# A change to a kernel

A Trainium2 kernel in Tile for eight cores. Each change is traced through the code before it is run; then its result is given, and at the end why.

## The inputs

From the reference program:

~~~python
D_MODEL = 1024
BATCH = 1
SEQ = 512
DEPTH = 1
DEC_BATCH = 1
DEC_SEQ = 256
PAST_LEN = 128
HEAD_DIM = 64
A_Q_HEADS = 8
A_KV_HEADS = 2
A_GROUP = A_Q_HEADS // A_KV_HEADS
B_WINDOWS = (128, 512, 2048)
B_DILATIONS = (1, 4, 16)
B_N_GROUPS = len(B_WINDOWS)
B_HEADS_PER_GROUP = 4
B_HEADS = B_N_GROUPS * B_HEADS_PER_GROUP
D_FF = 4 * D_MODEL
GRID_W = 64
AXIAL_THETA = 10000.0
PARTIAL_THETA = 500000.0
PARTIAL_ROPE_DIM = HEAD_DIM // 4
Q_BLOCK = 128
EPS = 1e-6
A_Q_W = A_Q_HEADS * HEAD_DIM
A_KV_W = A_KV_HEADS * HEAD_DIM
B_W = B_HEADS * HEAD_DIM
B_OUT_W = B_HEADS_PER_GROUP * HEAD_DIM
IN_SPLITS = (A_Q_W, A_KV_W, A_KV_W, B_W, B_W, B_W, D_MODEL, D_MODEL)
IN_W = sum(IN_SPLITS)
kernel_name = "hybrid_axial_gqa_dilated_encoder"
_drawn_inputs = setup_float32
def setup_float32(seed: int = 0) -> dict:
    key = jax.random.key(0)
    ks = jax.random.split(key, 13)
    f32 = jnp.float32
    def w(k, shape, fan_in):
        return jax.random.normal(k, shape, f32) * (fan_in ** -0.5)
    def gain(k, shape):
        return 1.0 + 0.02 * jax.random.normal(k, shape, f32)
    return {
        "x_prompt": jax.random.normal(ks[0], (BATCH, SEQ, D_MODEL), f32),
        "x_sample": jax.random.normal(ks[1], (DEC_BATCH, DEC_SEQ, D_MODEL), f32),
        "w_in": w(ks[2], (DEPTH, D_MODEL, IN_W), D_MODEL),
        "w_a_out": w(ks[3], (DEPTH, A_Q_W, D_MODEL), A_Q_W),
        "w_b_out": w(ks[4], (DEPTH, B_OUT_W, D_MODEL), B_OUT_W),
        "w_out": w(ks[5], (DEPTH, D_MODEL, D_MODEL), D_MODEL),
        "g_mix": gain(ks[6], (DEPTH, D_MODEL)),
        "q_gain": gain(ks[7], (DEPTH, HEAD_DIM)),
        "k_gain": gain(ks[8], (DEPTH, HEAD_DIM)),
        "g_mlp": gain(ks[9], (DEPTH, D_MODEL)),
        "w_up": w(ks[10], (DEPTH, D_MODEL, D_FF), D_MODEL),
        "w_down": w(ks[11], (DEPTH, D_FF, D_MODEL), D_FF),
        "g_final": gain(ks[12], (D_MODEL,)),
    }
def setup_float32(seed=0):
    import zlib
    import numpy as np
    out = dict(_drawn_inputs(seed))
    spreads = {}
    factors = {'g_mix': 8.0, 'q_gain': 8.0, 'k_gain': 8.0, 'g_mlp': 9.121, 'g_final': 8.251}
    for name, (base, spread) in spreads.items():
        noise = np.random.default_rng([zlib.crc32(name.encode()), seed]).standard_normal(out[name].shape)
        drawn = base * np.exp(spread * noise) if base else spread * noise
        out[name] = __import__('jax').numpy.asarray(drawn.astype(out[name].dtype))
    for name, factor in factors.items():
        out[name] = (out[name] * factor).astype(out[name].dtype)
    return out
def setup_inputs():
    return {k: jnp.asarray(v).astype(jnp.bfloat16) for k, v in setup_float32(0).items()}
~~~

## The kernel

This version passes the check below. Parts that the changes do not touch are left out, as marked.

~~~python
import numpy as np
import ml_dtypes
import concourse.bass as bass
import concourse.tile as tile
from concourse import mybir
G8 = [list(range(8))]
BF = mybir.dt.bfloat16
F16 = mybir.dt.float16
F32 = mybir.dt.float32
ALU = mybir.AluOpType
AF = mybir.ActivationFunctionType
AX = mybir.AxisListType
EPS = 1e-6
NEG = -1.0e30
OWN = (0, 1, 4)
OTH = (2, 3, 5)
# ... lines 17 to 19 left out
def _tile_pos(tau, h):
    p = np.arange(128)
    hh = h if tau in OWN else 1 - h
# ... lines 23 to 25 left out
def _tables():
    tab = np.zeros((2, 128, 6, 160), np.float16)
    fa = 10000.0 ** (-(np.arange(16) * 2.0) / 32)
    fb = 500000.0 ** (-(np.arange(8) * 2.0) / 16)
    for h in range(2):
        for i, tau in enumerate(OWN + OTH):
# ... lines 32 to 35 left out
            ang = np.concatenate([ar, ar, ac, ac], 1)
            ab = np.concatenate([ab, ab], 1)
            tab[h, :, i] = np.concatenate([np.cos(ang), np.sin(ang), np.cos(ab), np.sin(ab)], 1)
    return tab
def _masks():
    m = np.zeros((2, 128, 16, 128), np.float32)
    def win(q, k, half, dil):
        d = q[:, None] - k[None, :]
        return (np.abs(d) <= half) & (d % dil == 0)
    for h in range(2):
        oks = []
        for tau in OWN:
            q = _tile_pos(tau, h)
            kts = (0, 1, 2, 3) if tau < 4 else (4, 5)
            oks += [win(q, _tile_pos(kt, h), 64, 1) for kt in kts]
            oks += [win(q, q, 256, 4), win(q, q, 1024, 16)]
# ... lines 52 to 67 stand in the diff
    j = pid_s & 3
    h = (pid_s >> 2) & 1
    oh = 1 - h
    j1 = (pid_s >> 1) & 1
    j0 = pid_s & 1
    h_act = (nc.scalar.partition_id() >> 2) & 1
    h_dve = (nc.vector.partition_id() >> 2) & 1
    eye = np.eye(128, dtype=np.float32)
    tab_d = nc.inline_tensor(_tables(), name="rope_tab")
    msk_d = nc.inline_tensor(_masks(), name="att_mask")
    idb_d = nc.inline_tensor(eye.astype(ml_dtypes.bfloat16), name="ident_b")
    idh_d = nc.inline_tensor(eye.astype(np.float16), name="ident_h")
    sel_d = nc.inline_tensor(_sel(), name="sel_c")
    pair_d = nc.inline_tensor(_pair(), name="pair_c")
    w_in = ins["w_in"][0]
    xp = ins["x_prompt"][0]
    xs = ins["x_sample"][0]
    with tc.sbuf_pool(name="sb", bufs=1) as sb, tc.psum_pool(name="pt", bufs=2) as pt, tc.psum_pool(name="pm", bufs=3) as pm, \
            tc.sbuf_pool(name="wk", bufs=2) as wk, tc.sbuf_pool(name="ov", bufs=1) as ovl:
        def T(shape, dt, name):
            return sb.tile(shape, dt, name=name)
        def O(shape, dt, name, offset):
            return ovl.tile(shape, dt, name=name, offset=offset)
        def MM():
            return pm.tile([128, 2, 512], F32, name="mm")
        ident = T([128, 128], BF, "ident")
        identh = T([128, 128], F16, "identh")
        masks = T([128, 16, 128], BF, "masks")
        tab = T([128, 6, 160], F16, "tab")
# ... lines 97 to 116 stand in the diff
        wg = T([128, 8, 256], BF, "wg")
        wgs = T([128, 8, 256], F16, "wgs")
        wa = T([128, 4, 1024], BF, "wa")
        wb = T([128, 2, 1024], BF, "wb")
        wo = T([128, 8, 1024], BF, "wo")
        wu = T([128, 8, 512], BF, "wu")
        wd = T([128, 4, 1024], BF, "wd")
        xp4 = xp.rearrange("(a f) d -> f a d", f=4)
        xs4 = xs.rearrange("(a f) d -> f a d", f=4)
        S = nc.sync
        def ld_x(tau):
            hh = h if tau in OWN else oh
            if tau >= 4:
                for c1 in range(2):
                    S.dma_start(out=x_t[tau][c1 * 64:(c1 + 1) * 64, :], in_=xs4[bass.ds(2 * hh + c1, 1)].rearrange("o a d -> (o a) d"))
# ... lines 132 to 161 stand in the diff
        S.dma_start(out=x_own[0:64, :], in_=xo_src.rearrange("b f a d -> (b f a) d"))
        xo_src = xs.rearrange("(b a f) d -> b f a d", b=2, f=4)[bass.ds(j0, 1)][:, bass.ds(2 * h + j1, 1)]
        S.dma_start(out=x_own[64:96, :], in_=xo_src.rearrange("b f a d -> (b f a) d"))
        S.dma_start(out=gmlp[:], in_=ins["g_mlp"][0].rearrange("(k p) -> p k", p=128))
        wov = ins["w_out"][0].rearrange("(k p) c -> p k c", p=128)
        for c in range(2):
            S.dma_start(out=wo[:, 4 * c:4 * c + 4, :], in_=wov[:, 4 * c:4 * c + 4, :])
# ... lines 169 to 193 stand in the diff
        def xpose(tau):
            i = (OWN + OTH).index(tau)
            tp = pt.tile([128, 8, 128], BF, name="tp")
            for k in range(8):
                nc.tensor.transpose(tp[:, k, :], x_t[tau][:, k * 128:(k + 1) * 128], ident[:])
            if i % 2:
                nc.scalar.activation(xT[:, :, tau, :], tp[:], AF.Copy)
            else:
# ... lines 202 to 317 stand in the diff
            tau = OWN[i]
            k0, nk = (0, 4) if i < 2 else (4, 2)
            w = nk * 128
            nb = nk + 2
            msk = masks[:, 6 * i:6 * i + nb, :]
            sa = MM()
            for hd in range(2):
                nc.tensor.matmul(sa[:, hd, 0:w], QX[0:64, i, hd, :], KT[0:64, k0:k0 + nk, :].rearrange("p t c -> p (t c)"), start=True, stop=True)
            nma = wk.tile([128, 2], F32, name="nma")
            nc.vector.tensor_reduce(nma[:], sa[:, :, 0:w], axis=AX.X, op=ALU.max, negate=True)
            dg = wk.tile([128, 2, 128], BF, name="dg")
            for hd in range(2):
                nc.vector.tensor_scalar(dg[:, hd, :], ident[:], nma[:, hd:hd + 1], None, ALU.mult)
            sbt = MM()
            sf = sbt[:].rearrange("p a b -> p (a b)")
            nc.tensor.matmul(sf[:, 0:w], ident[:], msk[:, 0:nk, :].rearrange("p t c -> p (t c)"), start=True, stop=False, skip_group_check=True)
            nc.tensor.matmul(sf[:, 0:w], QX[64:128, i, 0, :], KT[64:128, k0:k0 + nk, :].rearrange("p t c -> p (t c)"), start=False, stop=True, skip_group_check=True)
            for g in range(2):
                c0 = w + 128 * g
                nc.tensor.matmul(sf[:, c0:c0 + 128], ident[:], msk[:, nk + g, :], start=True, stop=False, skip_group_check=True)
# ... lines 338 to 341 left out
            nc.vector.tensor_scalar(mk[:, 0:nb, :], msk, nmb[:], None, ALU.add)
            st = MM()
            for b in range(nk // 2):
                nc.tensor.matmul(st[:, b, :], onesb[:], dg[:].rearrange("p a c -> p (a c)").unsqueeze(1).to_broadcast([128, 2, 256]), start=True, stop=False, skip_group_check=True)
                for e in range(2):
                    nc.tensor.matmul(st[:, b, e * 256:e * 256 + 256], KT[0:64, k0 + 2 * b + e, :], QX[0:64, i, 0:2, :].rearrange("p a c -> p (a c)"), start=False, stop=e == 1, skip_group_check=True)
            PA = wk.tile([128, 4, 2, 128], BF, name="PA")
            nc.scalar.activation(PA[:, 0:nk].rearrange("p a b c -> p (a b c)"), st[:].rearrange("p a b -> p (a b)")[:, 0:nk * 256], AF.Exp, scale=0.125)
            st2 = MM()
            s2 = st2[:].rearrange("p a b -> p (a b)")
            for b in range(nb):
                if b < nk:
                    kap, qap = KT[64:128, k0 + b, :], QX[64:128, i, 0, :]
                else:
                    kap, qap = QX[64:128, i, 3 + b - nk, :], QX[64:128, i, 1 + b - nk, :]
                nc.tensor.matmul(s2[:, b * 128:b * 128 + 128], mk[:, b, :], ident[:], start=True, stop=False, skip_group_check=True)
                nc.tensor.matmul(s2[:, b * 128:b * 128 + 128], kap, qap, start=False, stop=True, skip_group_check=True)
            PB = wk.tile([128, 6, 128], BF, name="PB")
            nc.scalar.activation(PB[:, 0:nb].rearrange("p a c -> p (a c)"), s2[:, 0:nb * 128], AF.Exp, scale=0.125)
# ... lines 361 to 369 stand in the diff
            nc.vector.reciprocal(rd[:], ov[:, :, 64:65].rearrange("p a o -> p (a o)"))
            on = wk.tile([128, 3, 64], BF, name="on")
            nc.vector.scalar_tensor_tensor(on[:], ov[:, :, 0:64], 0.5, rd[:].unsqueeze(2).to_broadcast([128, 3, 64]), ALU.mult, ALU.mult)
            to = pt.tile([128, 8, 128], BF, name="tp")
            nc.tensor.transpose(to[:, 0, :], on[:, 0:2, :].rearrange("p a d -> p (a d)"), ident[:])
            nc.tensor.transpose(to[0:64, 1, :], on[:, 2, :], ident[:])
            ns, f0, fw = (2, 0, 64) if i < 2 else (4, 64, 32)
            for sd, src, P in ((sendA, to[:, 0, :], 128), (sendB, to[0:64, 1, :], 64)):
                for dup in range(2):
                    b0 = 4 * dup + (2 * i if i < 2 else 0)
                    dst = sd[:, b0:b0 + ns, f0:f0 + fw]
                    sv = src.rearrange("p (s f) -> p s f", f=fw)
                    if dup:
# ... lines 383 to 390 stand in the diff
            (rs,) = cc.sems
            n1 = cc.remote_dma_broadcast_einops(recvA[:], sendA[:], remote_sem=rs, rearrange="R p S f -> S p R f")
            n2 = cc.remote_dma_broadcast_einops(recvB[:], sendB[:], remote_sem=rs, rearrange="R p S f -> S p R f")
            cc.wait_inc(rs, n1 + n2, acquire=[recvA[:], recvB[:]])
        oA = T([128, 4, 96], BF, "oA")
        oB = T([128, 2, 96], BF, "oB")
        nc.vector.tensor_copy(oA[:], recvA[:, bass.ds(4 * h_dve, 4), :])
        rB = recvB[:].rearrange("p (a b) f -> p a b f", b=2)
        for e in range(2):
            nc.vector.tensor_copy(oB[64 * e:64 * e + 64], rB[:, bass.ds(2 * h_dve, 2), e, :])
        mixT = T([128, 8, 96], BF, "mixT")
        for b in range(2):
            yab = MM()
            for mm in range(4):
                m = 4 * b + mm
                for k in range(4):
                    nc.tensor.matmul(yab[:, 0, mm * 96:mm * 96 + 96], wa[:, k, m * 128:(m + 1) * 128], oA[:, k, :], start=k == 0, stop=k == 3)
            for mm in range(4):
# ... lines 409 to 416 stand in the diff
        x1g = T([128, 8, 96], BF, "x1g")
# ... lines 418 to 429 stand in the diff
                cc.wait_inc(cc.sems[b], n1, acquire=[x1F[b][:]])
        xn = MM()
        x1x = O([96, 4, 257], F32, "x1x", 19456)
        s1 = wk.tile([96, 1], F32, name="s1")
        for n in range(2):
            for k in range(8):
                nc.tensor.matmul(xn[0:96, n, :], mixT[:, k, :], wo[:, k, n * 512:(n + 1) * 512], start=k == 0, stop=False)
            nc.tensor.matmul(xn[0:96, n, :], ident[0:96, 0:96], x_own[:, n * 512:(n + 1) * 512], start=False, stop=True)
        nc.scalar.activation(x1x[:, :, 0:256], xn[0:96].rearrange("p a (b c) -> p (a b) c", c=256), AF.Copy)
        junk = wk.tile([128, 1024], BF, name="junk")
        nc.scalar.activation(junk[0:96], xn[0:96].rearrange("p a b -> p (a b)"), AF.Square, accum_out=s1[:])
        ms = wk.tile([96, 1], F32, name="ms")
        nc.vector.tensor_scalar(ms[:], s1[:], 1.0 / 1024, EPS, ALU.mult, ALU.add)
# ... lines 443 to 462 stand in the diff
            nc.vector.tensor_tensor(uP[:, m].rearrange("p t r a -> p r t a"), rl[:].rearrange("p (r t a) -> p r t a", t=4, a=16), up[m // 2][:, m % 2, :].rearrange("p (r t a) -> p r t a", t=4, a=16), ALU.mult)
        for m2 in range(2):
            rl = wk.tile([128, 512], F32, name="rl")
            nc.scalar.activation(rl[:], up[2][:, m2, :], AF.Relu)
# ... lines 467 to 514 stand in the diff
~~~

## The check

Each version is built for the chip and then run in the instruction-level simulator with its race detector on. The run must end, and the outputs must be finite and agree with the reference within bounds. A version can fail by a data race, a semaphore race, a deadlock, NaN or inf, wrong values, a read of memory that it has not written, or a refusal by the build. The simulator fills memory that was never written with NaN and refuses most reads of bytes that still belong to an earlier tile. Tile gives a tile its slot at its first write; tiles of one tag take their slots in the order in which the code first writes them, while other ready work may be reordered; a deadlock over slots is found when the kernel is built.

## Change 1, to the kernel above

~~~diff
--- before.py
+++ after.py
@@ -52,16 +52,14 @@
         m[h] = np.where(np.stack(oks, 1), 0.0, NEG)
     return m.astype(ml_dtypes.bfloat16)
 def _sel():
-    s = np.zeros((128, 4, 64), np.float32)
+    s = np.zeros((128, 2, 32), np.float32)
     for p in range(128):
-        for t in range(4):
+        for t in range(2):
             s[p, t, 16 * t + p % 16] = 1.0
     return s.astype(ml_dtypes.bfloat16)
 def _pair():
     p = np.arange(128)
-    a = (p[:, None] % 64 == p[None] % 64)
-    b = (p[:, None] % 32 == p[None] % 32)
-    return np.stack([a, b], 1).astype(np.float32)
+    return (p[:, None] % 32 == p[None] % 32).astype(np.float32)
 def kernel(tc, ins, outs):
     nc = tc.nc
     pid_s = nc.sync.partition_id()
@@ -97,20 +95,16 @@
         gmix = T([128, 8], BF, "gmix")
         gmlp = T([128, 8], BF, "gmlp")
         qkg = T([128, 3, 64], BF, "qkg")
-        sel = T([128, 4, 64], BF, "sel")
-        pair = T([128, 2, 128], F32, "pair")
-        gfP = T([128, 512], BF, "gfP")
-        gfS = T([128, 256], BF, "gfS")
+        sel = T([128, 2, 32], BF, "sel")
+        pair = T([128, 128], F32, "pair")
+        gf = T([128, 256], BF, "gf")
         wq = O([128, 8, 832], BF, "wq", 0)
         wqs = O([128, 8, 832], F16, "wqs", 13312)
         x_t = [O([128, 1024], BF, f"x{i}", 26624 + 2048 * i) for i in range(6)]
         xT = O([128, 8, 6, 128], BF, "xT", 38912)
-        ysP = O([128, 4, 1024], BF, "ysP", 0)
-        ysS = O([128, 2, 1024], BF, "ysS", 8192)
-        yrP = O([128, 4, 1024], BF, "yrP", 26624)
-        yrS = O([128, 2, 1024], BF, "yrS", 34816)
-        finP = O([128, 8, 512], BF, "finP", 38912)
-        finS = O([128, 8, 256], BF, "finS", 47104)
+        ys = [O([128, 2, 1024], BF, f"ys{g}", 4096 * g) for g in range(3)]
+        yr = [O([128, 2, 1024], BF, f"yr{g}", 26624 + 4096 * g) for g in range(3)]
+        fin = [O([128, 8, 256], BF, f"fin{g}", 38912 + 4096 * g) for g in range(3)]
         uP = O([128, 4, 4, 8, 16], BF, "uP", 13312)
         uS = O([128, 4, 2, 8, 16], BF, "uS", 17408)
         x_own = T([96, 1024], BF, "x_own")
@@ -132,30 +126,37 @@
             else:
                 S.dma_start(out=x_t[tau][:], in_=xp4[bass.ds(2 * hh + tau % 2, 1)].rearrange("o a d -> (o a) d"))
         wv = w_in.rearrange("(k p) c -> p k c", p=128)
+        wv4 = w_in.rearrange("(k p) (g c) -> p k g c", p=128, c=256)
         def ld_w(k0, k1):
             def seg(slot, n, col):
                 S.dma_start(out=wq[:, k0:k1, 64 * slot:64 * slot + n], in_=wv[:, k0:k1, bass.ds(col, n)])
-            seg(2, 128, 128 * j)
-            seg(4, 64, 512 + 64 * j1)
-            seg(5, 64, 640 + 64 * j1)
-            for slot, base in ((6, 2304), (0, 2304 + 256), (1, 2304 + 512), (7, 1536), (8, 1536 + 256), (9, 1536 + 512), (10, 768), (11, 768 + 256), (12, 768 + 512)):
-                seg(slot, 64, base + 64 * j)
+            def seg3(slot, g0, g1):
+                for k in range(k0, k1):
+                    S.dma_start(out=wq[:, k, 64 * slot:64 * (slot + g1 - g0)].rearrange("p (g c) -> p g c", c=64), in_=wv4[:, k, g0:g1, bass.ds(64 * j, 64)])
+            seg(0, 128, 128 * j)
+            seg(2, 64, 512 + 64 * j1)
+            seg(3, 64, 640 + 64 * j1)
+            seg(4, 64, 2304 + 64 * j)
+            seg3(5, 6, 9)
+            seg3(8, 3, 6)
+            seg3(11, 10, 12)
         nc.scalar.dma_start(out=ident[:], in_=idb_d[:, :])
         nc.scalar.dma_start(out=gmix[:], in_=ins["g_mix"][0].rearrange("(k p) -> p k", p=128))
         nc.scalar.dma_start(out=identh[:], in_=idh_d[:, :])
         ld_x(0)
+        ld_w(0, 2)
         ld_x(1)
-        ld_w(0, 4)
+        ld_w(2, 5)
         ld_x(4)
-        ld_w(4, 8)
+        ld_w(5, 8)
+        S.dma_start(out=tab[:], in_=tab_d[bass.ds(h, 1)].rearrange("o p t c -> (o p) t c"))
+        for i, g in enumerate(("q_gain", "q_gain", "k_gain")):
+            nc.scalar.dma_start(out=qkg[:, i, :], in_=ins[g][0].partition_broadcast(128))
         for tau in OTH:
             ld_x(tau)
+        S.dma_start(out=masks[:], in_=msk_d[bass.ds(h, 1)].rearrange("o p t c -> (o p) t c"))
         S.dma_start(out=wg[:, :, 0:128], in_=wv[:, :, bass.ds(3072 + 128 * pid_s, 128)])
         S.dma_start(out=wg[:, :, 128:256], in_=wv[:, :, bass.ds(4096 + 128 * pid_s, 128)])
-        S.dma_start(out=tab[:], in_=tab_d[bass.ds(h, 1)].rearrange("o p t c -> (o p) t c"))
-        for i, g in enumerate(("q_gain", "q_gain", "k_gain")):
-            S.dma_start(out=qkg[:, i, :], in_=ins[g][0].partition_broadcast(128))
-        S.dma_start(out=masks[:], in_=msk_d[bass.ds(h, 1)].rearrange("o p t c -> (o p) t c"))
         S.dma_start(out=wa[:], in_=ins["w_a_out"][0].rearrange("(k p) c -> p k c", p=128))
         S.dma_start(out=wb[:], in_=ins["w_b_out"][0].rearrange("(k p) c -> p k c", p=128))
         xo_src = xp.rearrange("(b a f) d -> b f a d", b=2, f=4)[bass.ds(j0, 1)][:, bass.ds(2 * h + j1, 1)]
@@ -169,25 +170,23 @@
         S.dma_start(out=wu[:], in_=ins["w_up"][0].rearrange("(k p) c -> p k c", p=128))
         S.dma_start(out=wd[:], in_=ins["w_down"][0].rearrange("(k p) c -> p k c", p=128))
         S.dma_start(out=sel[:], in_=sel_d[:, :, :])
-        S.dma_start(out=pair[:], in_=pair_d[:, :, :])
-        for c in range(2):
-            S.dma_start(out=gfP[c * 64:c * 64 + 64, :], in_=ins["g_final"][c * 512:c * 512 + 512].partition_broadcast(64))
+        S.dma_start(out=pair[:], in_=pair_d[:, :])
         for c in range(4):
-            S.dma_start(out=gfS[c * 32:c * 32 + 32, :], in_=ins["g_final"][c * 256:c * 256 + 256].partition_broadcast(32))
+            S.dma_start(out=gf[c * 32:c * 32 + 32, :], in_=ins["g_final"][c * 256:c * 256 + 256].partition_broadcast(32))
         mhalf = T([128, 16], F32, "mhalf")
         nc.gpsimd.memset(mhalf[:], -0.5)
         onesb = T([128, 128], BF, "onesb")
         nc.gpsimd.memset(onesb[:], 1.0)
-        onesf = T([128, 128], F32, "onesf")
-        nc.gpsimd.memset(onesf[:], 1.0)
-        V = T([128, 6, 4, 65], BF, "V")
-        nc.gpsimd.memset(V[:, :, :, 64:65], 1.0)
+        zf = T([128, 3, 13, 66], F16, "zf")
+        nc.gpsimd.memset(zf[:, :, :, 64:65], 1.0)
+        zx = T([128, 3, 4, 66], F16, "zx")
+        nc.gpsimd.memset(zx[:, :, :, 64:65], 1.0)
         KT = T([128, 6, 128], F16, "KT")
         QX = T([128, 3, 5, 128], F16, "QX")
         def rstd(ss, n, P, scale, name):
             t = wk.tile([P, n], F32, name=name + "_m")
             nc.vector.tensor_scalar(t[:], ss, scale, EPS, ALU.mult, ALU.add)
-            r = T([P, n], F32, name + "_r")
+            r = wk.tile([P, n], F32, name=name + "_r")
             nc.gpsimd.tensor_tensor(r[:], t[:], mhalf[0:P, 0:n], ALU.pow)
             return r
         ssq = T([128, 6], F32, "ssq")
@@ -202,116 +201,107 @@
                 nc.vector.tensor_copy(xT[:, :, tau, :], tp[:])
             junk = wk.tile([128, 1024], BF, name="junk")
             nc.scalar.activation(junk[:], x_t[tau][:], AF.Square, accum_out=ssq[:, i:i + 1])
-        for tau in OWN:
-            xpose(tau)
+        def scale_w(k0, k1):
+            for k in range(k0, k1):
+                nc.vector.tensor_scalar(wqs[:, k, :], wq[:, k, :], gmix[:, k:k + 1], None, ALU.mult)
+        zo = [MM() for _ in range(3)]
+        def qkv(i, k0, k1):
+            for k in range(k0, k1):
+                nc.tensor.matmul(zo[i][:, 0, 0:384], xT[:, k, OWN[i], :], wqs[:, k, 0:384], start=k == 0, stop=k == 7)
+                nc.tensor.matmul(zo[i][:, 1, 0:448], xT[:, k, OWN[i], :], wqs[:, k, 384:832], start=k == 0, stop=k == 7)
+        xpose(0)
+        scale_w(0, 2)
+        qkv(0, 0, 2)
+        xpose(1)
+        qkv(1, 0, 2)
+        scale_w(2, 5)
+        qkv(0, 2, 5)
+        qkv(1, 2, 5)
+        xpose(4)
+        qkv(2, 0, 5)
         r_own = rstd(ssq[:, 0:3], 3, 128, 1.0 / 1024, "rown")
-        for k in range(8):
-            nc.vector.tensor_scalar(wqs[:, k, :], wq[:, k, :], gmix[:, k:k + 1], None, ALU.mult)
-        qko = T([128, 3, 9, 64], F16, "qko")
-        qkx = T([128, 3, 2, 64], F16, "qkx")
-        def rope_norm(z_a, z_b, dst_a, dst_b, nh, nb, ti, name):
-            n = 3 * nh
-            zr_ = z_a.rearrange("p t a d -> p (t a) d")
-            sq4 = wk.tile([128, 3, nh, 64], F32, name="sq" + name, bufs=1)
-            sq = sq4[:].rearrange("p t a d -> p (t a) d")
-            nc.vector.tensor_tensor(sq, zr_, zr_, ALU.mult)
-            s3 = wk.tile([128, n], F32, name="s3" + name)
-            nc.vector.tensor_reduce(s3[:], sq, axis=AX.X, op=ALU.add)
-            rq = rstd(s3[:], n, 128, 1.0 / 64, "rq" + name)
-            zg = wk.tile([128, 3, nh, 64], F32, name="zg" + name, bufs=1)
-            nc.gpsimd.tensor_tensor(zg[:], z_a, qkg[:, 3 - nh:3, :].unsqueeze(1).to_broadcast([128, 3, nh, 64]), ALU.mult)
-            qn = zg
-            nc.vector.tensor_tensor(qn[:].rearrange("p t a d -> p (t a) d"), zg[:].rearrange("p t a d -> p (t a) d"), rq[:].unsqueeze(2).to_broadcast([128, n, 64]), ALU.mult)
-            t1 = wk.tile([128, 3, nh, 64], F32, name="sq" + name, bufs=1)
-            t2 = wk.tile([128, 3, nh, 64], F32, name="t2" + name, bufs=1)
-            nc.vector.tensor_tensor(t1[:], qn[:], tab[:, ti:ti + 3, 0:64].unsqueeze(2).to_broadcast([128, 3, nh, 64]), ALU.mult)
-            nc.vector.tensor_tensor(t2[:], qn[:], tab[:, ti:ti + 3, 64:128].unsqueeze(2).to_broadcast([128, 3, nh, 64]), ALU.mult)
-            def hv(ap, half, w):
-                return ap.rearrange("p t a (b s e) -> p t (a b) s e", s=2, e=w)[:, :, :, half, :]
-            nc.vector.tensor_tensor(hv(dst_a, 0, 16), hv(t1[:], 0, 16), hv(t2[:], 1, 16), ALU.subtract)
-            nc.vector.tensor_tensor(hv(dst_a, 1, 16), hv(t1[:], 1, 16), hv(t2[:], 0, 16), ALU.add)
-            u1 = wk.tile([128, 3, nb, 16], F32, name="u1" + name, bufs=1)
-            u2 = wk.tile([128, 3, nb, 16], F32, name="u2" + name, bufs=1)
-            nc.vector.tensor_tensor(u1[:], z_b, tab[:, ti:ti + 3, 128:144].unsqueeze(2).to_broadcast([128, 3, nb, 16]), ALU.mult)
-            nc.vector.tensor_tensor(u2[:], z_b, tab[:, ti:ti + 3, 144:160].unsqueeze(2).to_broadcast([128, 3, nb, 16]), ALU.mult)
-            nc.vector.tensor_tensor(dst_b[:, :, :, 0:8], u1[:, :, :, 0:8], u2[:, :, :, 8:16], ALU.subtract)
-            nc.vector.tensor_tensor(dst_b[:, :, :, 8:16], u1[:, :, :, 8:16], u2[:, :, :, 0:8], ALU.add)
-        zo = [MM() for _ in range(3)]
-        for kh in range(2):
-            for i, tau in enumerate(OWN):
-                for k in range(4 * kh, 4 * kh + 4):
-                    nc.tensor.matmul(zo[i][:, 0, 0:448], xT[:, k, tau, :], wqs[:, k, 0:448], start=k == 0, stop=k == 7)
-                    nc.tensor.matmul(zo[i][:, 1, 0:384], xT[:, k, tau, :], wqs[:, k, 448:832], start=k == 0, stop=k == 7)
-        zao = wk.tile([128, 3, 3, 64], F32, name="zao", bufs=1)
-        zbo = wk.tile([128, 3, 6, 16], F32, name="zbo", bufs=1)
-        for i, tau in enumerate(OWN):
-            z0, r = zo[i], r_own[:, i:i + 1]
-            h0 = z0[:, 0, 0:448].rearrange("p (a d) -> p a d", d=64)
-            h1 = z0[:, 1, 0:384].rearrange("p (a d) -> p a d", d=64)
-            nc.scalar.activation(zao[:, i], h0[:, 2:5, :], AF.Copy, scale=r)
-            nc.scalar.activation(zbo[:, i], h1[:, :, 0:16], AF.Copy, scale=r)
-            nc.scalar.activation(qko[:, i, 3:9, 16:64], h1[:, :, 16:64], AF.Copy, scale=r)
-            nc.vector.tensor_scalar(V[:, tau, 0:2, 0:64], h0[:, 0:2, :], r, None, ALU.mult)
-            nc.vector.tensor_scalar(V[:, tau, 2:4, 0:64], h0[:, 5:7, :], r, None, ALU.mult)
+        scale_w(5, 8)
+        tg_o = T([128, 3, 2, 3, 64], F16, "tg_o")
+        tg_x = T([128, 3, 2, 64], F16, "tg_x")
+        tcs = tab[:, :, 0:128].rearrange("p t (s d) -> p t s d", d=64)
+        for i in range(3):
+            nc.gpsimd.tensor_tensor(tg_o[:, i], tcs[:, i].unsqueeze(2).to_broadcast([128, 2, 3, 64]), qkg[:].unsqueeze(1).to_broadcast([128, 2, 3, 64]), ALU.mult)
+        for i in range(3):
+            nc.gpsimd.tensor_tensor(tg_x[:, i], tcs[:, 3 + i], qkg[:, 2:3, :].to_broadcast([128, 2, 64]), ALU.mult)
+        def lohi(ap, s, e):
+            return ap.rearrange("p a (b s e) -> p (a b) s e", s=2, e=e)[:, :, s, :]
+        def rope_own(i):
+            tau = OWN[i]
+            z, r = zo[i], r_own[:, i:i + 1]
+            zi = zf[:, i]
+            nc.vector.tensor_scalar(zi[:, 0:6, 0:64], z[:, 0, 0:384].rearrange("p (a d) -> p a d", d=64), r, None, ALU.mult)
+            nc.scalar.activation(zi[:, 6:13, 0:64], z[:, 1, 0:448].rearrange("p (a d) -> p a d", d=64), AF.Copy, scale=r)
+            sq = wk.tile([128, 3, 64], F32, name="sq")
+            nc.vector.tensor_tensor(sq[:], zi[:, 0:3, 0:64], zi[:, 0:3, 0:64], ALU.mult)
+            s3 = wk.tile([128, 3], F32, name="s3")
+            nc.vector.tensor_reduce(s3[:], sq[:], axis=AX.X, op=ALU.add)
+            rq = rstd(s3[:], 3, 128, 1.0 / 64, "rq")
+            t12 = wk.tile([128, 2, 3, 64], F16, name="t12")
+            nc.vector.tensor_tensor(t12[:], zi[:, 0:3, 0:64].unsqueeze(1).to_broadcast([128, 2, 3, 64]), tg_o[:, i], ALU.mult)
+            c = wk.tile([128, 3, 64], F16, name="c")
+            nc.vector.tensor_tensor(lohi(c[:], 0, 16), lohi(t12[:, 0], 0, 16), lohi(t12[:, 1], 1, 16), ALU.subtract)
+            nc.vector.tensor_tensor(lohi(c[:], 1, 16), lohi(t12[:, 0], 1, 16), lohi(t12[:, 1], 0, 16), ALU.add)
+            u12 = wk.tile([128, 2, 6, 16], F16, name="u12")
+            tb = tab[:, i, 128:160].rearrange("p (s d) -> p s d", s=2)
+            nc.vector.tensor_tensor(u12[:], zi[:, 5:11, 0:16].unsqueeze(1).to_broadcast([128, 2, 6, 16]), tb.unsqueeze(2).to_broadcast([128, 2, 6, 16]), ALU.mult)
+            nc.vector.tensor_tensor(zi[:, 5:11, 0:8], u12[:, 0, :, 0:8], u12[:, 1, :, 8:16], ALU.subtract)
+            nc.vector.tensor_tensor(zi[:, 5:11, 8:16], u12[:, 0, :, 8:16], u12[:, 1, :, 0:8], ALU.add)
+            qn = wk.tile([128, 3, 64], F16, name="qn")
+            nc.vector.tensor_tensor(qn[:], c[:], rq[:].unsqueeze(2).to_broadcast([128, 3, 64]), ALU.mult)
+            tq = pt.tile([128, 8, 128], F16, name="tp")
+            for n, sl in enumerate((5, 8, 9, 10, 6, 7)):
+                nc.tensor.transpose(tq[64:128, n, :], zi[:, sl, 0:64], identh[:])
+            for n, sl in enumerate((2, 0, 1)):
+                nc.tensor.transpose(tq[0:64, n, :], qn[:, sl, :], identh[:])
+            nc.vector.tensor_copy(KT[:, tau, :], tq[:, 0, :])
+            nc.scalar.activation(QX[64:128, i, 2:5], tq[64:128, 3:6, :], AF.Copy)
+            nc.vector.tensor_copy(QX[:, i, 0:2], tq[:, 1:3, :])
+        for i in range(3):
+            qkv(i, 5, 8)
+            rope_own(i)
         for tau in OTH:
             xpose(tau)
         r_oth = rstd(ssq[:, 3:6], 3, 128, 1.0 / 1024, "roth")
-        rope_norm(zao[:], zbo[:], qko[:, :, 0:3, :], qko[:, :, 3:9, :], 3, 6, 0, "o")
-        zax = wk.tile([128, 3, 1, 64], F32, name="zax", bufs=1)
-        zbx = wk.tile([128, 3, 1, 16], F32, name="zbx", bufs=1)
         zz = [MM(), MM()]
         for i, tau in enumerate(OTH):
             z0 = zz[i // 2][:, i % 2, 0:256]
             for k in range(8):
-                nc.tensor.matmul(z0, xT[:, k, tau, :], wqs[:, k, 256:512], start=k == 0, stop=k == 7)
-            r = r_oth[:, i:i + 1]
-            hh = z0.rearrange("p (a d) -> p a d", d=64)
-            nc.scalar.activation(zax[:, i, 0, :], hh[:, 0, :], AF.Copy, scale=r)
-            nc.scalar.activation(zbx[:, i, 0, :], hh[:, 3, 0:16], AF.Copy, scale=r)
-            nc.scalar.activation(qkx[:, i, 1, 16:64], hh[:, 3, 16:64], AF.Copy, scale=r)
-            nc.vector.tensor_scalar(V[:, tau, 2:4, 0:64], hh[:, 1:3, :], r, None, ALU.mult)
-        rope_norm(zax[:], zbx[:], qkx[:, :, 0:1, :], qkx[:, :, 1:2, :], 1, 1, 3, "x")
-        for k in range(8):
-            nc.vector.tensor_scalar(wgs[:, k, :], wg[:, k, :], gmix[:, k:k + 1], None, ALU.mult)
-        rb = MM()
-        for i, tau in enumerate(OWN + OTH):
-            r = (r_own if i < 3 else r_oth)[:, i % 3:i % 3 + 1]
-            dr = wk.tile([128, 128], F32, name="dr")
-            nc.vector.tensor_scalar(dr[:], ident[:], r, None, ALU.mult)
-            nc.tensor.matmul(rb[:, tau // 4, (tau % 4) * 128:(tau % 4) * 128 + 128], onesf[:], dr[:], start=True, stop=True)
-        rbc = T([128, 768], F32, "rbc")
-        nc.scalar.activation(rbc[:, 0:512], rb[:, 0, :], AF.Copy)
-        nc.scalar.activation(rbc[:, 512:768], rb[:, 1, 0:256], AF.Copy)
-        tgs = T([128, 8, 2, 96], BF, "tgs")
-        tgr = T([128, 8, 2, 96], BF, "tgr")
-        for m in range(2):
-            g = MM()
-            for k in range(8):
-                nc.tensor.matmul(g[:, 0, :], wgs[:, k, m * 128:m * 128 + 128], xT[:, k, 0:4, :].rearrange("p t c -> p (t c)"), start=k == 0, stop=k == 7)
-                nc.tensor.matmul(g[:, 1, 0:256], wgs[:, k, m * 128:m * 128 + 128], xT[:, k, 4:6, :].rearrange("p t c -> p (t c)"), start=k == 0, stop=k == 7)
-            zr = wk.tile([128, 8, 96], F32, name="zr")
-            nc.vector.tensor_tensor(zr[:, :, 0:64], g[:, 0, :].rearrange("p (s f) -> p s f", f=64), rbc[:, 0:512].rearrange("p (s f) -> p s f", f=64), ALU.mult)
-            nc.vector.tensor_tensor(zr[:, :, 64:96], g[:, 1, 0:256].rearrange("p (s f) -> p s f", f=32), rbc[:, 512:768].rearrange("p (s f) -> p s f", f=32), ALU.mult)
-            nc.scalar.activation(tgs[:, bass.ds(4 * h_act, 4), m, :], zr[:, 0:4, :], AF.Tanh, scale=0.5)
-            nc.scalar.activation(tgs[:, bass.ds(4 - 4 * h_act, 4), m, :], zr[:, 4:8, :], AF.Tanh, scale=0.5)
-        with tc.collective(replica_groups=G8, shared_outs=[tgr[:]], sems=1, stream="g") as cc:
-            (rs,) = cc.sems
-            n1 = cc.remote_dma_broadcast_einops(tgr[:].rearrange("p s m f -> p s (m f)"), tgs[:].rearrange("p s m f -> p s (m f)"), remote_sem=rs, rearrange="R p S f -> S p R f")
-            cc.wait_inc(rs, n1, acquire=[tgr[:]])
-        for i, tau in enumerate(OWN):
-            tq = pt.tile([128, 8, 128], F16, name="tp")
-            for n, sl in enumerate((2, 0, 1)):
-                nc.tensor.transpose(tq[0:64, n, :], qko[:, i, sl, :], identh[:])
-            for n, sl in enumerate((3, 6, 7, 8, 4, 5)):
-                nc.tensor.transpose(tq[64:128, n, :], qko[:, i, sl, :], identh[:])
-            nc.scalar.activation(KT[:, tau, :], tq[:, 0, :], AF.Copy)
-            nc.vector.tensor_copy(QX[:, i, 0:2], tq[:, 1:3, :])
-            nc.vector.tensor_copy(QX[64:128, i, 2:5], tq[64:128, 3:6, :])
+                nc.tensor.matmul(z0, xT[:, k, tau, :], wqs[:, k, 128:384], start=k == 0, stop=k == 7)
+            nc.scalar.activation(zx[:, i, :, 0:64], z0.rearrange("p (a d) -> p a d", d=64), AF.Copy, scale=r_oth[:, i:i + 1])
+        sq = wk.tile([128, 3, 64], F32, name="sq")
+        nc.vector.tensor_tensor(sq[:], zx[:, :, 0, 0:64], zx[:, :, 0, 0:64], ALU.mult)
+        s3 = wk.tile([128, 3], F32, name="s3")
+        nc.vector.tensor_reduce(s3[:], sq[:], axis=AX.X, op=ALU.add)
+        rq = rstd(s3[:], 3, 128, 1.0 / 64, "rq")
+        t12 = wk.tile([128, 3, 2, 64], F16, name="t12")
+        nc.vector.tensor_tensor(t12[:], zx[:, :, 0:1, 0:64].to_broadcast([128, 3, 2, 64]), tg_x[:], ALU.mult)
+        c = wk.tile([128, 3, 64], F16, name="c")
+        def hv(ap, s):
+            return ap.rearrange("p t (b s e) -> p t b s e", s=2, e=16)[:, :, :, s, :]
+        nc.vector.tensor_tensor(hv(c[:], 0), hv(t12[:, :, 0], 0), hv(t12[:, :, 1], 1), ALU.subtract)
+        nc.vector.tensor_tensor(hv(c[:], 1), hv(t12[:, :, 0], 1), hv(t12[:, :, 1], 0), ALU.add)
+        u12 = wk.tile([128, 3, 2, 16], F16, name="u12")
+        nc.vector.tensor_tensor(u12[:], zx[:, :, 3:4, 0:16].to_broadcast([128, 3, 2, 16]), tab[:, 3:6, 128:160].rearrange("p t (s d) -> p t s d", s=2), ALU.mult)
+        nc.vector.tensor_tensor(zx[:, :, 3, 0:8], u12[:, :, 0, 0:8], u12[:, :, 1, 8:16], ALU.subtract)
+        nc.vector.tensor_tensor(zx[:, :, 3, 8:16], u12[:, :, 0, 8:16], u12[:, :, 1, 0:8], ALU.add)
+        qn = wk.tile([128, 3, 64], F16, name="qn")
+        nc.vector.tensor_tensor(qn[:], c[:], rq[:].unsqueeze(2).to_broadcast([128, 3, 64]), ALU.mult)
         tq = pt.tile([128, 8, 128], F16, name="tp")
-        for i, tau in enumerate(OTH):
-            nc.tensor.transpose(tq[:, i, :], qkx[:, i, :, :], identh[:])
-        nc.scalar.activation(KT[:, 2:4, :], tq[:, 0:2, :], AF.Copy)
+        for i in range(3):
+            nc.tensor.transpose(tq[64:128, i, :], zx[:, i, 3, 0:64], identh[:])
+        for i in range(3):
+            nc.tensor.transpose(tq[0:64, i, :], qn[:, i, :], identh[:])
+        nc.vector.tensor_copy(KT[:, 2:4, :], tq[:, 0:2, :])
         nc.scalar.activation(KT[:, 5, :], tq[:, 2, :], AF.Copy)
+        def val(tau, which):
+            if tau in OWN:
+                return zf[:, OWN.index(tau), (3, 4, 11, 12)[which], 0:65]
+            return zx[:, OTH.index(tau), 1 + which, 0:65]
         sendA = T([128, 8, 96], BF, "sendA")
         sendB = T([64, 8, 96], BF, "sendB")
         def attn(i):
@@ -361,9 +351,9 @@
             o = pt.tile([128, 512], F32, name="tp")
             for hd in range(2):
                 for b in range(nk):
-                    nc.tensor.matmul(o[:, hd * 65:hd * 65 + 65], PA[:, b, hd, :], V[:, k0 + b, 2, :], start=b == 0, stop=b == nk - 1)
+                    nc.tensor.matmul(o[:, hd * 65:hd * 65 + 65], PA[:, b, hd, :], val(k0 + b, 0), start=b == 0, stop=b == nk - 1)
             for b in range(nb):
-                vap = V[:, k0 + b, 3, :] if b < nk else V[:, tau, b - nk, :]
+                vap = val(k0 + b, 1) if b < nk else val(tau, 2 + b - nk)
                 nc.tensor.matmul(o[:, 130:195], PB[:, b, :], vap, start=b == 0, stop=b == nb - 1)
             ov = o[:, 0:195].rearrange("p (a d) -> p a d", d=65)
             rd = wk.tile([128, 3], F32, name="rd")
@@ -383,8 +373,42 @@
                         nc.scalar.activation(dst, sv, AF.Copy)
                     else:
                         nc.vector.tensor_copy(dst, sv)
-        for i in range(3):
-            attn(i)
+        for k in range(8):
+            nc.gpsimd.tensor_scalar(wgs[:, k, :], wg[:, k, :], gmix[:, k:k + 1], None, ALU.mult)
+        rbc = T([128, 768], F32, "rbc")
+        tgs = T([128, 8, 2, 96], BF, "tgs")
+        tgr = T([128, 8, 2, 96], BF, "tgr")
+        def gate_r():
+            rb = MM()
+            for i, tau in enumerate(OWN + OTH):
+                r = (r_own if i < 3 else r_oth)[:, i % 3:i % 3 + 1]
+                dh = wk.tile([128, 2, 128], BF, name="dh")
+                nc.vector.tensor_scalar(dh[:, 0], ident[:], r, None, ALU.mult)
+                nc.vector.scalar_tensor_tensor(dh[:, 1], ident[:], r, dh[:, 0], ALU.mult, ALU.subtract)
+                for e in range(2):
+                    nc.tensor.matmul(rb[:, tau // 4, (tau % 4) * 128:(tau % 4) * 128 + 128], onesb[:], dh[:, e], start=e == 0, stop=e == 1)
+            nc.scalar.activation(rbc[:, 0:512], rb[:, 0, :], AF.Copy)
+            nc.scalar.activation(rbc[:, 512:768], rb[:, 1, 0:256], AF.Copy)
+        def gate(m):
+            g = MM()
+            for k in range(8):
+                nc.tensor.matmul(g[:, 0, :], wgs[:, k, m * 128:m * 128 + 128], xT[:, k, 0:4, :].rearrange("p t c -> p (t c)"), start=k == 0, stop=k == 7)
+                nc.tensor.matmul(g[:, 1, 0:256], wgs[:, k, m * 128:m * 128 + 128], xT[:, k, 4:6, :].rearrange("p t c -> p (t c)"), start=k == 0, stop=k == 7)
+            zr = wk.tile([128, 8, 96], F32, name="zr")
+            nc.vector.tensor_tensor(zr[:, :, 0:64], g[:, 0, :].rearrange("p (s f) -> p s f", f=64), rbc[:, 0:512].rearrange("p (s f) -> p s f", f=64), ALU.mult)
+            nc.vector.tensor_tensor(zr[:, :, 64:96], g[:, 1, 0:256].rearrange("p (s f) -> p s f", f=32), rbc[:, 512:768].rearrange("p (s f) -> p s f", f=32), ALU.mult)
+            nc.scalar.activation(tgs[:, bass.ds(4 * h_act, 4), m, :], zr[:, 0:4, :], AF.Tanh, scale=0.5)
+            nc.scalar.activation(tgs[:, bass.ds(4 - 4 * h_act, 4), m, :], zr[:, 4:8, :], AF.Tanh, scale=0.5)
+        attn(0)
+        gate_r()
+        gate(0)
+        attn(1)
+        gate(1)
+        attn(2)
+        with tc.collective(replica_groups=G8, shared_outs=[tgr[:]], sems=1, stream="g") as cc:
+            (rs,) = cc.sems
+            n1 = cc.remote_dma_broadcast_einops(tgr[:].rearrange("p s m f -> p s (m f)"), tgs[:].rearrange("p s m f -> p s (m f)"), remote_sem=rs, rearrange="R p S f -> S p R f")
+            cc.wait_inc(rs, n1, acquire=[tgr[:]])
         recvA = T([128, 8, 96], BF, "recvA")
         recvB = T([64, 8, 96], BF, "recvB")
         with tc.collective(replica_groups=G8, shared_outs=[recvA[:], recvB[:]], sems=1, stream="a") as cc:
@@ -409,8 +433,8 @@
                 m = 4 * b + mm
                 for k in range(2):
                     nc.tensor.matmul(yab[:, 1, mm * 96:mm * 96 + 96], wb[:, k, m * 128:(m + 1) * 128], oB[:, k, :], start=k == 0, stop=k == 1)
-            ma = wk.tile([128, 4, 96], F32, name="ma", bufs=1)
-            mb = wk.tile([128, 4, 96], F32, name="mb", bufs=1)
+            ma = wk.tile([128, 4, 96], F16, name="ma")
+            mb = wk.tile([128, 4, 96], F16, name="mb")
             nc.vector.scalar_tensor_tensor(ma[:], tgr[:, 4 * b:4 * b + 4, 0, :], 1.0, yab[:, 0, 0:384].rearrange("p (a b) -> p a b", b=96), ALU.add, ALU.mult)
             nc.vector.scalar_tensor_tensor(mb[:], tgr[:, 4 * b:4 * b + 4, 1, :], 1.0, yab[:, 1, 0:384].rearrange("p (a b) -> p a b", b=96), ALU.add, ALU.mult)
             nc.vector.tensor_tensor(mixT[:, 4 * b:4 * b + 4, :], ma[:], mb[:], ALU.add)
@@ -418,12 +442,18 @@
         x1F = [O([128, 8, 4, 96], BF, f"x1F{b}", 26624 + 6144 * b) for b in range(2)]
         xo = MM()
         with tc.collective(replica_groups=G8, shared_outs=[x1F[0][:], x1F[1][:]], sems=2, stream="x") as cc:
-            for b in range(2):
+            def xop(b, kh):
                 for mm in range(4):
                     m = 4 * b + mm
-                    for k in range(8):
-                        nc.tensor.matmul(xo[:, b, mm * 96:mm * 96 + 96], wo[:, k, m * 128:(m + 1) * 128], mixT[:, k, :], start=k == 0, stop=False)
-                    nc.tensor.matmul(xo[:, b, mm * 96:mm * 96 + 96], x_own[:, m * 128:(m + 1) * 128], ident[0:96, 0:96], start=False, stop=True)
+                    dst = xo[:, b, mm * 96:mm * 96 + 96]
+                    for k in range(4 * kh, 4 * kh + 4):
+                        nc.tensor.matmul(dst, wo[:, k, m * 128:(m + 1) * 128], mixT[:, k, :], start=mm == 0 and k == 0, stop=False, skip_group_check=True)
+                    if kh:
+                        nc.tensor.matmul(dst, x_own[:, m * 128:(m + 1) * 128], ident[0:96, 0:96], start=False, stop=mm == 3, skip_group_check=True)
+            xop(0, 0)
+            xop(1, 0)
+            for b in range(2):
+                xop(b, 1)
                 nc.vector.tensor_tensor(x1g[:, 4 * b:4 * b + 4, :], xo[:, b, 0:384].rearrange("p (a b) -> p a b", b=96), gmlp[:, 4 * b:4 * b + 4].unsqueeze(2).to_broadcast([128, 4, 96]), ALU.mult)
                 n1 = cc.remote_dma_broadcast_einops(x1F[b][:], x1g[:, 4 * b:4 * b + 4, :], remote_sem=cc.sems[b], repeat="R p k f -> S p R k f")
             for b in range(2):
@@ -443,20 +473,28 @@
         r2 = wk.tile([96, 1], F32, name="r2")
         nc.vector.reciprocal(r2[:], ms[:])
         nc.vector.tensor_copy(x1x[:, :, 256:257], r2[:].unsqueeze(1).to_broadcast([96, 4, 1]))
-        x1P = O([128, 2, 257], F32, "x1P", 23584)
-        x1S = T([128, 257], F32, "x1S")
-        for c in range(2):
-            S.dma_start(out=x1P[c * 64:c * 64 + 64], in_=x1x[0:64, 2 * c:2 * c + 2, :])
+        x1G = O([128, 3, 257], F32, "x1G", 23584)
         for c in range(4):
-            S.dma_start(out=x1S[c * 32:c * 32 + 32], in_=x1x[64:96, c, :])
+            for g in range(3):
+                S.dma_start(out=x1G[c * 32:c * 32 + 32, g, :], in_=x1x[32 * g:32 * g + 32, c, :])
         up = [MM() for _ in range(3)]
-        for b in range(2):
-            for kk in range(4):
-                k = 4 * b + kk
-                for m in range(4):
-                    lw = wu[:, k, m * 128:(m + 1) * 128]
-                    nc.tensor.matmul(up[m // 2][:, m % 2, :].rearrange("p (r f) -> p r f", f=64), lw, x1F[b][:, :, kk, 0:64], start=k == 0, stop=k == 7, skip_group_check=True)
-                    nc.tensor.matmul(up[2][:, m // 2, (m % 2) * 256:(m % 2) * 256 + 256].rearrange("p (r f) -> p r f", f=32), lw, x1F[b][:, :, kk, 64:96], start=k == 0 and m % 2 == 0, stop=k == 7, skip_group_check=True)
+        def up_p(b, kk, m):
+            k = 4 * b + kk
+            nc.tensor.matmul(up[m // 2][:, m % 2, :].rearrange("p (r f) -> p r f", f=64), wu[:, k, m * 128:(m + 1) * 128], x1F[b][:, :, kk, 0:64], start=k == 0, stop=k == 7, skip_group_check=True)
+        def up_s(b, kk, m):
+            k = 4 * b + kk
+            nc.tensor.matmul(up[2][:, m // 2, (m % 2) * 256:(m % 2) * 256 + 256].rearrange("p (r f) -> p r f", f=32), wu[:, k, m * 128:(m + 1) * 128], x1F[b][:, :, kk, 64:96], start=k == 0 and m % 2 == 0, stop=k == 7, skip_group_check=True)
+        with tc.manual_schedule(engines={mybir.EngineType.PE}):
+            for m in range(4):
+                for kk in range(4):
+                    up_p(0, kk, m)
+                    up_s(0, kk, m)
+            for m in range(4):
+                for kk in range(4):
+                    up_p(1, kk, m)
+            for m in range(4):
+                for kk in range(4):
+                    up_s(1, kk, m)
         for m in range(4):
             rl = wk.tile([128, 512], F32, name="rl")
             nc.scalar.activation(rl[:], up[m // 2][:, m % 2, :], AF.Relu)
@@ -467,48 +505,49 @@
             for e in range(2):
                 c0 = 256 * e
                 nc.vector.tensor_tensor(uS[:, 2 * m2 + e].rearrange("p t r a -> p r t a"), rl[:, c0:c0 + 256].rearrange("p (r t a) -> p r t a", t=2, a=16), up[2][:, m2, c0:c0 + 256].rearrange("p (r t a) -> p r t a", t=2, a=16), ALU.mult)
-        def down(u, ys, nt):
-            for t in range(nt):
+        def down(g):
+            u, t0 = ((uP, 0), (uP, 2), (uS, 0))[g]
+            for t in range(2):
                 dn = MM()
-                for k in range(4):
-                    for n in range(2):
-                        nc.tensor.matmul(dn[:, n, :], u[:, k, t].rearrange("p r a -> p (r a)"), wd[:, k, n * 512:(n + 1) * 512], start=k == 0, stop=k == 3)
-                nc.scalar.activation(ys[:, t, 0:512], dn[:, 0, :], AF.Copy)
-                nc.vector.tensor_copy(ys[:, t, 512:1024], dn[:, 1, :])
-        def exch(ys, yr, stream):
-            with tc.collective(replica_groups=G8, shared_outs=[yr[:]], sems=1, stream=stream) as cc:
-                n1 = cc.remote_dma_broadcast_einops(yr[:], ys[:], remote_sem=cc.sems[0], rearrange="R (S a) t f -> S (R a) t f")
-                cc.wait_inc(cc.sems[0], n1, acquire=[yr[:]])
-        def finish(yr, nt, rows, x1, r2c, gf, fin, pr, stream):
-            nch = 128 // rows
-            w = 1024 // nch
+                for n in range(2):
+                    for k in range(4):
+                        nc.tensor.matmul(dn[:, n, :], u[:, k, t0 + t].rearrange("p r a -> p (r a)"), wd[:, k, n * 512:(n + 1) * 512], start=k == 0, stop=k == 3)
+                nc.scalar.activation(ys[g][:, t, 0:512], dn[:, 0, :], AF.Copy)
+                nc.vector.tensor_copy(ys[g][:, t, 512:1024], dn[:, 1, :])
+        def exch(g):
+            with tc.collective(replica_groups=G8, shared_outs=[yr[g][:]], sems=1, stream=f"y{g}") as cc:
+                n1 = cc.remote_dma_broadcast_einops(yr[g][:], ys[g][:], remote_sem=cc.sems[0], rearrange="R (S a) t f -> S (R a) t f")
+                cc.wait_inc(cc.sems[0], n1, acquire=[yr[g][:]])
+        ov0 = outs[0][0].rearrange("(b g a f) (c d) -> g b c a f d", b=2, g=2, f=4, c=4)
+        ov1 = outs[1][0].rearrange("(b a f) (c d) -> b c a f d", b=2, f=4, c=4)
+        def finish(g):
             yn = pt.tile([128, 512], F32, name="tp")
-            for t in range(nt):
-                for c in range(nch):
-                    nc.tensor.matmul(yn[c * rows:(c + 1) * rows, 0:w], sel[:, t, 0:rows], yr[:, t, c * w:(c + 1) * w], start=t == 0, stop=t == nt - 1, skip_group_check=True)
-            f = wk.tile([128, 512], F32, name="f", bufs=1)
-            ynv = yn[:, 0:w].rearrange("p (a b) -> p a b", b=256)
-            nc.vector.scalar_tensor_tensor(f[:, 0:w].rearrange("p (a b) -> p a b", b=256), ynv, r2c, x1, ALU.mult, ALU.add)
+            for t in range(2):
+                for c in range(4):
+                    nc.tensor.matmul(yn[c * 32:(c + 1) * 32, 0:256], sel[:, t, :], yr[g][:, t, c * 256:(c + 1) * 256], start=t == 0, stop=t == 1, skip_group_check=True)
+            f = wk.tile([128, 256], F32, name="f")
+            nc.vector.scalar_tensor_tensor(f[:], yn[:, 0:256], x1G[:, g, 256:257], x1G[:, g, 0:256], ALU.mult, ALU.add)
             s2 = wk.tile([128, 1], F32, name="s2")
             junk = wk.tile([128, 1024], BF, name="junk")
-            nc.scalar.activation(junk[:, 0:w], f[:, 0:w], AF.Square, accum_out=s2[:])
+            nc.scalar.activation(junk[:, 0:256], f[:], AF.Square, accum_out=s2[:])
             sp = pt.tile([128, 512], F32, name="tp")
-            nc.tensor.matmul(sp[:, 0:1], pair[:, pr, :], s2[:], start=True, stop=True)
-            rf = rstd(sp[:, 0:1], 1, 128, 1.0 / 1024, "rf%d" % pr)
-            fo = T([128, w], BF, "fo%d" % pr)
-            nc.vector.scalar_tensor_tensor(fo[:], f[:, 0:w], rf[:], gf[:], ALU.mult, ALU.mult)
-            with tc.collective(replica_groups=G8, shared_outs=[fin[:]], sems=1, stream=stream) as cc:
-                n1 = cc.remote_dma_broadcast_einops(fin[:], fo[:], remote_sem=cc.sems[0], repeat="R p f -> S p R f")
-                cc.wait_inc(cc.sems[0], n1, acquire=[fin[:]])
-            ov_ = outs[pr][0].rearrange("(b a f) (c d) -> c a f b d", b=2, f=4, c=nch)
-            for c in range(nch):
-                eng = nc.sync if c % 2 == 0 else nc.scalar
-                fv = fin[c * rows:(c + 1) * rows].rearrange("p (f b) d -> p f b d", b=2)
-                for ff in range(4):
-                    eng.dma_start(out=ov_[c][:, ff], in_=fv[:, ff])
-        down(uP, ysP, 4)
-        exch(ysP, yrP, "yp")
-        down(uS, ysS, 2)
-        exch(ysS, yrS, "ys")
-        finish(yrP, 4, 64, x1P[:, :, 0:256], x1P[:, 0, 256:257], gfP, finP, 0, "fp")
-        finish(yrS, 2, 32, x1S[:, 0:256].unsqueeze(1), x1S[:, 256:257], gfS, finS, 1, "fs")
+            nc.tensor.matmul(sp[:, 0:1], pair[:], s2[:], start=True, stop=True)
+            rf = rstd(sp[:, 0:1], 1, 128, 1.0 / 1024, "rf")
+            fo = wk.tile([128, 256], BF, name="fo")
+            nc.vector.scalar_tensor_tensor(fo[:], f[:], rf[:], gf[:], ALU.mult, ALU.mult)
+            with tc.collective(replica_groups=G8, shared_outs=[fin[g][:]], sems=1, stream=f"f{g}") as cc:
+                n1 = cc.remote_dma_broadcast_einops(fin[g][:], fo[:], remote_sem=cc.sems[0], repeat="R p f -> S p R f")
+                cc.wait_inc(cc.sems[0], n1, acquire=[fin[g][:]])
+            ovg = ov0[g] if g < 2 else ov1
+            for b in range(2):
+                eng = nc.sync if b == 0 else nc.scalar
+                eng.dma_start(out=ovg[b], in_=fin[g][:].rearrange("p (f b) d -> p f b d", b=2)[:, :, b])
+        down(0)
+        exch(0)
+        down(1)
+        exch(1)
+        finish(0)
+        down(2)
+        exch(2)
+        finish(1)
+        finish(2)
~~~

### Trace

1. Hunks in diff order.
- `_sel` becomes (128,2,32); `_pair` becomes one 128x128 matrix.
- Tiles: `sel`, `pair`, `gf`; overlay lists `ys`, `yr`, `fin` of three each.
- Loads: slots of `wq` renumbered, `seg3` added, load order changed, `qkg` moved to the scalar queue.
- `V` replaced by `zf`, `zx` (F16); `onesf` gone; `rstd` result moves to `wk`.
- Projection and rope: `qkv`, `scale_w`, `rope_own`, `tg_o`, `tg_x`, `val`; tags `sq`, `s3`, `t12`, `c`, `u12`, `qn`.
- Gate moved between the `attn` calls, with `dh`; its collective "g" moves after `attn(2)`.
- `ma`, `mb` become F16; `xop` splits the K loop.
- `x1P`, `x1S` become `x1G` at offset 23584; `up` order is fixed by `manual_schedule` on PE.
- `down`, `exch`, `finish` run per group g.

2. Weight slots. `wv4` cuts 5120 columns into 20 groups of 256. `seg3(5, 6, 9)` gives 1536, 1792, 2048 (B keys); `seg3(8, 3, 6)` gives 768, 1024, 1280 (B queries); `seg3(11, 10, 12)` gives 2560, 2816 (B values 1 and 2). Slot 4 is 2304, slot 2 is 512, slot 3 is 640. All 13 slots, 832 columns, are written for k 0-1, 2-4 and 5-7.

3. Are heads still matched to their uses? `zo` bank 0 holds slots 0-5 (384 columns), bank 1 slots 6-12 (448). `zi` 0:3 is q, q, k, which fits `qkg`. The transposes `(5, 8, 9, 10, 6, 7)` give k0, q0, q1, q2, k1, k2, the order of the removed `(3, 6, 7, 8, 4, 5)`. For OTH, `wqs[:, k, 128:384]` is slots 2-5: kA, vA, vB0, kB0, and `val` takes `1 + which`, so vA or vB0. For OWN it takes 3, 4, 11, 12. The ones column is written by `nc.gpsimd.memset(zf[:, :, :, 64:65], 1.0)` and its twin for `zx`, so `0:65` is fully written.

4. Rope. Gain times cos and sin is built in `tg_o`; the norm factor is applied last by `qn`. Multiplication per row commutes with the rotation. Magnitudes in `t12` are at most a few hundred, inside F16. The in-place rewrite of `zi[:, 5:11, 0:16]` reads only `u12`, a separate tile.

5. PSUM slots. `pm` has three slots of two banks, `pt` two slots of one: 8 banks. `zo` takes all three `pm` slots; `zz` comes after `rope_own`, whose reads free them. `tq` and the xpose tiles share `tp` in code order, and each is drained by copies already listed. No cycle arises there.

6. `gate_r` puts six 128-column groups into banks 0 and 1, each `start=e == 0`. A start clears the bits of the whole bank, but each earlier group has by then received both its matmuls in code order. The split `dh[:, 1] = r*ident - dh[:, 0]` restores r to more than bf16 precision.

7. `xop`: start only at `mm == 0 and k == 0`. The Trainium skill's PSUM page gives this as a legal idiom: one clear per bank, later groups with disjoint columns find clear bits and overwrite. `xop(b, 1)` has k from 4 to 7, so it never starts. Banks 0 and 1 of `xo` are separate, so the DVE read of bank 0 does not meet the PE writes of `xop(1, 1)`.

8. `up`: bank 0 of `up[2]` is cleared by m=0, k=0; m=1 then overwrites columns 256-511; m=2 clears bank 1. The reordered loops keep the start first in each bank.

9. Overlay space of pool `ov`, in bytes per partition. `ys[g]` ends at 3*4096 = 12288, below `uP` at 13312. `uP` is 4*4*8*16*2 = 4096, ending at 17408; `uS` adds 2048, ending at 19456, where `x1x` starts. `x1x` is 4*257*4 = 4112, ending at 23568. `yr[g]` runs 26624 to 38912, `fin[g]` 38912 to 51200.

10. Does `x1G` fit its gap? It is `O([128, 3, 257], F32, "x1G", 23584)`: 3*257*4 = 3084, ending at 26668. The old `x1P` was 2*257*4 = 2056, ending at 25640. The next region, `x1F[0]` and later `yr[0]`, starts at 26624. So `x1G` covers 26624 to 26668, 44 bytes into both. These are the last 11 floats of `x1G[:, 2, :]`, the r2 column included.

11. First overlap, `x1F[0]` then `x1G`: `x1G` can be written only when `x1F[0]` is released, after the `up_p(0, ...)` and `up_s(0, ...)` matmuls. Those need `wu` and `x1F` only, so this overlap only delays.

12. Second overlap, `x1G` then `yr[0]`. `yr[0]` is first written by `exch(0)`, through `shared_outs=[yr[g][:]]`. `x1G` is written earlier, by the `S.dma_start(out=x1G[...])` loop, and its last readers are `finish(0)`, `finish(1)` and `finish(2)`: `x1G[:, g, 256:257], x1G[:, g, 0:256]`. A release depends on all accessors, so `yr[0]` gets its bytes only after the read in `finish(2)`.

13. Is that a cycle? In `finish(0)` the operand `yn` comes from `sel[:, t, :], yr[g][:, t, ...]` with g=0, hence from `exch(0)`. The `x1G` read of `finish(0)` takes `yn[:, 0:256]` as its other operand. So `yr[0]` waits for the release of `x1G`; that waits for `finish(0)`; that waits for `yr[0]`. The cycle closes with one tile on its own, on every schedule. It does not depend on timing. In the old code the region ended at 25640, so `yrP` waited only for `x1F`.

14. Could it surface otherwise? If slots were granted without the wait, `exch(0)` would overwrite the tail of group 2 of `x1G`, and `finish(2)` would read bytes that now belong to `yr[0]`. That is a wrong read, not a pass. The rule that a tile takes its bytes only after the earlier tile's release makes the cycle the expected form.

15. Remaining places. `yn` uses four 32-partition quadrants with a start in each at t=0, which are independent zero regions. `sel` maps row 16t + p%16, t at most 1, inside 32 columns. `fin` slots by rank 2f+b match `p (f b) d`.

16. The store `ovg[b]` has shape (4, 32, 4, 256) against (128, 4, 256). The element counts are equal (131072) and the order is the same. Whether the builder accepts unequal shapes the Trainium skill does not say, so no verdict rests on it.

17. Weighing: the layout, accumulation and slot mapping checks close. The certain fault is the 44-byte overrun of `x1G` into `yr[0]`, whose lifetimes require each other. The forecast is a deadlock over overlay space found at build; the lesser chances are a refusal of the final store's shape, or a read of overwritten `x1G` bytes.

Verdict before the run: it deadlocks (chance of passing: 5 in 100).

### Result

The version deadlocked.

~~~text
concourse.bass_interp.DeadlockException: Deadlock detected!
Tile yr0_137 (needed by I-1142, InstRemoteDMABroadcastHostgenTriggerAnt from kernel.py::518) is waiting for a slot of tag 'offset=26624 bytes=4096 bufs=1 align_bytes=32' of pool 'ov' (bufs=1); live tiles on the bytes of that tag's free slots: x1G_1016.
If tiles on the same bytes must be live at the same time, give one of them other bytes, for example with offset= or a larger ring window.
Core 0, ins I-1144, InstRemoteDMABroadcastHostgenTriggerAnt from kernel.py::519 deadlocked waiting for instruction I-1142, InstRemoteDMABroadcastHostgenTriggerAnt from kernel.py::518 to complete in instruction I-1144
Core 0, ins I-1145, InstRemoteWaitInc from kernel.py::520 deadlocked waiting for instruction I-1144, InstRemoteDMABroadcastHostgenTriggerAnt from kernel.py::519 to complete in instruction I-1145
Core 0, ins I-1145, InstRemoteWaitInc from kernel.py::520 deadlocked waiting for instruction I-1142, InstRemoteDMABroadcastHostgenTriggerAnt from kernel.py::518 to start in instruction I-1145
Core 0, ins I-1174, InstMatmult from kernel.py::527 deadlocked waiting for instruction I-1145, InstRemoteWaitInc from kernel.py::520 to complete in instruction I-1174
Core 0, ins I-1175, InstMatmult from kernel.py::527 deadlocked waiting for instruction I-1145, InstRemoteWaitInc from kernel.py::520 to complete in instruction I-1175
Core 0, ins I-1175, InstMatmult from kernel.py::527 deadlocked waiting for instruction I-1174, InstMatmult from kernel.py::527 to start in instruction I-1175
Core 0, ins I-1176, InstMatmult from kernel.py::527 deadlocked waiting for instruction I-1175, InstMatmult from kernel.py::527 to start in instruction I-1176
Core 0, ins I-1177, I
~~~

## Trying a fix

Steps 10, 12 and 13 found this fault: the message names yr0_137 at offset 26624 held off by x1G_1016, with I-1142 the waiting instruction. A repair must free yr[0] of x1G; the bytes of fin[2] serve, since fin[2] is written only after the last x1G read.

~~~diff
--- before.py
+++ after.py
@@ -474,5 +474,5 @@
         nc.vector.reciprocal(r2[:], ms[:])
         nc.vector.tensor_copy(x1x[:, :, 256:257], r2[:].unsqueeze(1).to_broadcast([96, 4, 1]))
-        x1G = O([128, 3, 257], F32, "x1G", 23584)
+        x1G = O([128, 3, 257], F32, "x1G", 47104)
         for c in range(4):
             for g in range(3):
~~~

x1G now takes 47104 to 50188, inside fin[2] and clear of yr, fin[0], fin[1] and x1x. Its earlier owner xT is last read by the gates; fin[2] follows the read of x1G in finish(2), so each wait points backwards. The pool does not grow. Chance of passing: 72 in 100.

The patched version passed the check.

The run confirms that the overlap was the fault; not run on a chip, the patched version cures it. It keeps the change's grouping and adds two waits: `x1G` is now written only after `xT` is released by the gate matmuls, and each peer's send into `fin[2]` waits for the `x1G` read on its receivers. The first holds up nothing further, since `x1x` already depends on `tgr`, hence on the gate matmuls. Lowering `uP`, `uS`, `x1x` and `x1G` itself by 1024 would likely serve too, untried: `x1G` would then run from 22560 to 25644.

## Why change 1 failed

Of tiles placed by offset that overlap, Tile keeps the first writes in program order, and each waits for the last use of the tiles written earlier on its bytes. The overlap therefore deadlocks because a use of the earlier tile needs the later tile's data. Before the change `x1P` was 2*257*4 = 2056 bytes and ended at 25640, short of 26624, with the remaining rows in `x1S`, a tile of pool `sb`.

On a chip. The build stops while the instructions are being ordered, so no program exists and nothing reaches a chip.

The trace in hindsight. The forecast was right. Step 10 decided it, and steps 12 and 13 closed the cycle.

Step 11 is false in "Those need `wu` and `x1F` only": the `up` tiles also need all three `pm` slots, which the reads of the last `yab`, `xo` and `xn` free without touching `x1G`. Its conclusion stands, since the message finds `x1G` live at the stop. Step 13's "on every schedule" holds: the code writes `x1G` before `yr[0]`, and Tile keeps that order for overlapping bytes.

Recounted and sound: 44 bytes, 11 floats, 12288, 17408, 19456, 23568, 38912, 51200.

The doubt in step 16 about unequal shapes in the final store is closed for the check by the patched version, which keeps that store. Step 14's alternative did not occur. The patched version's pass shows no second fault behind the first.

To carry over. When tiles placed by hand with `offset=` are merged or enlarged, add offset plus bytes for each and compare with the next tile's start; where two overlap, check whether the later tile's data is needed, directly or through other instructions, by any use of the earlier tile.
